# A change to a kernel

A Trainium2 kernel in Tile. Each change is traced through the code before it is run; then its result is given, and at the end why.

## The reference

~~~python
import jax, jax.numpy as jnp
from jax import lax
import numpy as np
D_MODEL = 1024
BATCH = 1
SEQ = 1024
DEPTH = 2
DEC_BATCH = 1
DEC_SEQ = 256
PAST_LEN = 128
GRID_W = 64
N_MEM = 256
D_MIX = 2 * D_MODEL
GROUP_W = D_MIX // 4
HEAD_DIM = 64
N_HEADS = GROUP_W // HEAD_DIM
N_KV_HEADS = 2
Q_PER_KV = N_HEADS // N_KV_HEADS
ROPE_PAIRS = HEAD_DIM // 4
ROPE_THETA = 10000.0
Q_BLOCK = 128
N_FOURIER_GROUPS = 4
FOURIER_W = GROUP_W // N_FOURIER_GROUPS
N_SGU_HEADS = 4
SGU_W = GROUP_W // N_SGU_HEADS
CHUNK = 128
N_MEM_HEADS = 4
MEM_HEAD_DIM = GROUP_W // N_MEM_HEADS
EPS = 1e-6
SPLIT_SIZES = (GROUP_W, N_KV_HEADS * HEAD_DIM, N_KV_HEADS * HEAD_DIM, GROUP_W,
               GROUP_W, GROUP_W, GROUP_W, GROUP_W, GROUP_W, GROUP_W, GROUP_W)
IN_W = sum(SPLIT_SIZES)
SPLIT_POINTS = tuple(int(v) for v in np.cumsum(SPLIT_SIZES)[:-1])
kernel_name = "hybrid_parallel_group_encoder"
def rms_norm(x, g):
    xf = x.astype(jnp.float32)
    y = xf * lax.rsqrt(jnp.mean(xf * xf, axis=-1, keepdims=True) + EPS)
    return (y * g.astype(jnp.float32)).astype(x.dtype)
def axial_rope_tables(S):
    rows = S // GRID_W
    row = jnp.broadcast_to(jnp.arange(rows, dtype=jnp.float32)[:, None], (rows, GRID_W)).reshape(S)
    col = jnp.broadcast_to(jnp.arange(GRID_W, dtype=jnp.float32)[None, :], (rows, GRID_W)).reshape(S)
    inv = ROPE_THETA ** (-jnp.arange(ROPE_PAIRS, dtype=jnp.float32) / ROPE_PAIRS)
    ang = jnp.stack([row[:, None] * inv, col[:, None] * inv], axis=1)
    return jnp.cos(ang), jnp.sin(ang)
def apply_axial_rope(x, cos, sin):
    B, S, H, _ = x.shape
    xr = x.astype(jnp.float32).reshape(B, S, H, 2, 2, ROPE_PAIRS)
    x1, x2 = xr[..., 0, :], xr[..., 1, :]
    c = cos[None, :, None]
    s = sin[None, :, None]
    out = jnp.stack([x1 * c - x2 * s, x2 * c + x1 * s], axis=-2)
    return out.reshape(B, S, H, HEAD_DIM).astype(x.dtype)
def self_attention(q, k, v):
    B, S = q.shape[0], q.shape[1]
    nblk = S // Q_BLOCK
    scale = HEAD_DIM ** -0.5
    qb = q.reshape(B, nblk, Q_BLOCK, N_KV_HEADS, Q_PER_KV, HEAD_DIM).transpose(1, 0, 2, 3, 4, 5)
    def one_block(qblk):
        s = jnp.einsum('bqkgd,bskd->bkgqs', qblk, k, preferred_element_type=jnp.float32) * scale
        p = jax.nn.softmax(s, axis=-1)
        return jnp.einsum('bkgqs,bskd->bqkgd', p.astype(v.dtype), v)
    o = lax.map(one_block, qb)
    return o.transpose(1, 0, 2, 3, 4, 5).reshape(B, S, N_HEADS * HEAD_DIM)
def fourier_mix(a, w_f):
    B, S, _ = a.shape
    ag = a.astype(jnp.float32).reshape(B, S, N_FOURIER_GROUPS, FOURIER_W)
    f = jnp.fft.fft2(ag, axes=(1, 3), norm='ortho').real
    y = jnp.einsum('bsgc,gcd->bsgd', f, w_f.astype(jnp.float32))
    return y.reshape(B, S, GROUP_W).astype(a.dtype)
def spatial_gating(u, vv, v_g, w_s, b_s):
    B, S, _ = u.shape
    vh = rms_norm(vv.reshape(B, S, N_SGU_HEADS, SGU_W), v_g)
    vc = vh.reshape(B, S // CHUNK, CHUNK, N_SGU_HEADS, SGU_W)
    sp = jnp.einsum('hpq,bnqhc->bnphc', w_s, vc) + b_s.T[None, None, :, :, None]
    return u * sp.reshape(B, S, GROUP_W)
def memory_attention(cq, mem, mem_g, w_mem_kv):
    B, S, _ = cq.shape
    kv = rms_norm(mem, mem_g) @ w_mem_kv
    mk, mv = jnp.split(kv, 2, axis=-1)
    M = mem.shape[1]
    mk = mk.reshape(B, M, N_MEM_HEADS, MEM_HEAD_DIM)
    mv = mv.reshape(B, M, N_MEM_HEADS, MEM_HEAD_DIM)
    qh = cq.reshape(B, S, N_MEM_HEADS, MEM_HEAD_DIM)
    s = jnp.einsum('bshd,bmhd->bhsm', qh, mk, preferred_element_type=jnp.float32) * (MEM_HEAD_DIM ** -0.5)
    p = jax.nn.softmax(s, axis=-1)
    o = jnp.einsum('bhsm,bmhd->bshd', p.astype(mv.dtype), mv)
    return o.reshape(B, S, GROUP_W)
def hybrid_layer(x, mem, cos, sin, pre_g, w_in, q_g, k_g, w_f, v_g, w_s, b_s, mem_g, w_mem_kv, w_out, post_g):
    B, S, _ = x.shape
    h = rms_norm(x, pre_g)
    z = h @ w_in
    (aq, ak, av, ag, fa, fg, su, sv, sg, mq, mg) = jnp.split(z, SPLIT_POINTS, axis=-1)
    q = rms_norm(aq.reshape(B, S, N_HEADS, HEAD_DIM), q_g)
    k = rms_norm(ak.reshape(B, S, N_KV_HEADS, HEAD_DIM), k_g)
    v = av.reshape(B, S, N_KV_HEADS, HEAD_DIM)
    q = apply_axial_rope(q, cos, sin)
    k = apply_axial_rope(k, cos, sin)
    o_att = self_attention(q, k, v) * jax.nn.silu(ag)
    o_four = fourier_mix(fa, w_f) * jax.nn.silu(fg)
    o_sgu = spatial_gating(su, sv, v_g, w_s, b_s) * jax.nn.silu(sg)
    o_mem = memory_attention(mq, mem, mem_g, w_mem_kv) * jax.nn.silu(mg)
    o = jnp.concatenate([o_att, o_four, o_sgu, o_mem], axis=-1) @ w_out
    return x + rms_norm(o, post_g)
def trunk(x, mem, pre_norm_g, w_in, q_norm_g, k_norm_g, w_fourier, sgu_norm_g, w_spatial,
          b_spatial, mem_norm_g, w_mem_kv, w_out, post_norm_g):
    cos, sin = axial_rope_tables(x.shape[1])
    for l in range(DEPTH):
        x = hybrid_layer(x, mem, cos, sin, pre_norm_g[l], w_in[l], q_norm_g[l], k_norm_g[l],
                         w_fourier[l], sgu_norm_g[l], w_spatial[l], b_spatial[l],
                         mem_norm_g[l], w_mem_kv[l], w_out[l], post_norm_g[l])
    return x
def setup_inputs(seed: int = 0) -> dict:
    key = jax.random.key(seed)
    ks = jax.random.split(key, 17)
    f32 = jnp.float32
    nrm = lambda k, shp, s: jax.random.normal(k, shp, f32) * s
    gain = lambda k, shp: 1.0 + 0.02 * jax.random.normal(k, shp, f32)
    return {
        "x_prompt": nrm(ks[0], (BATCH, SEQ, D_MODEL), 1.0),
        "x_sample": nrm(ks[1], (DEC_BATCH, DEC_SEQ, D_MODEL), 1.0),
        "mem_prompt": nrm(ks[2], (BATCH, N_MEM, D_MODEL), 1.0),
        "mem_sample": nrm(ks[3], (DEC_BATCH, N_MEM, D_MODEL), 1.0),
        "pre_norm_g": gain(ks[4], (DEPTH, D_MODEL)),
        "w_in": nrm(ks[5], (DEPTH, D_MODEL, IN_W), D_MODEL ** -0.5),
        "q_norm_g": gain(ks[6], (DEPTH, HEAD_DIM)),
        "k_norm_g": gain(ks[7], (DEPTH, HEAD_DIM)),
        "w_fourier": nrm(ks[8], (DEPTH, N_FOURIER_GROUPS, FOURIER_W, FOURIER_W), FOURIER_W ** -0.5),
        "sgu_norm_g": gain(ks[9], (DEPTH, N_SGU_HEADS, SGU_W)),
        "w_spatial": nrm(ks[10], (DEPTH, N_SGU_HEADS, CHUNK, CHUNK), CHUNK ** -0.5),
        "b_spatial": nrm(ks[11], (DEPTH, N_SGU_HEADS, CHUNK), 0.02),
        "mem_norm_g": gain(ks[12], (DEPTH, D_MODEL)),
        "w_mem_kv": nrm(ks[13], (DEPTH, D_MODEL, 2 * GROUP_W), D_MODEL ** -0.5),
        "w_out": nrm(ks[14], (DEPTH, D_MIX, D_MODEL), D_MIX ** -0.5),
        "post_norm_g": gain(ks[15], (DEPTH, D_MODEL)),
    }
def reference(x_prompt, x_sample, mem_prompt, mem_sample, pre_norm_g, w_in, q_norm_g, k_norm_g,
              w_fourier, sgu_norm_g, w_spatial, b_spatial, mem_norm_g, w_mem_kv, w_out, post_norm_g):
    y_prompt = trunk(x_prompt, mem_prompt, pre_norm_g, w_in, q_norm_g, k_norm_g, w_fourier,
                     sgu_norm_g, w_spatial, b_spatial, mem_norm_g, w_mem_kv, w_out, post_norm_g)
    y_sample = trunk(x_sample, mem_sample, pre_norm_g, w_in, q_norm_g, k_norm_g, w_fourier,
                     sgu_norm_g, w_spatial, b_spatial, mem_norm_g, w_mem_kv, w_out, post_norm_g)
    return (y_prompt, y_sample)
_drawn_inputs = setup_inputs
def setup_inputs(seed=0):
    import zlib
    import numpy as np
    out = dict(_drawn_inputs(seed))
    spreads = {}
    factors = {'q_norm_g': 8.0,
     'k_norm_g': 8.0,
     'sgu_norm_g': 3.386,
     'b_spatial': 3.215,
     'mem_norm_g': 8.0}
    for name, (base, spread) in spreads.items():
        noise = np.random.default_rng([zlib.crc32(name.encode()), seed]).standard_normal(out[name].shape)
        drawn = base * np.exp(spread * noise) if base else spread * noise
        out[name] = __import__('jax').numpy.asarray(drawn.astype(out[name].dtype))
    for name, factor in factors.items():
        out[name] = (out[name] * factor).astype(out[name].dtype)
    return out
~~~

## The kernel

This version passes the check below. Parts that the changes do not touch are left out, as marked.

~~~python
from contextlib import ExitStack
import numpy as np
import concourse.bass as bass
import concourse.tile as tile
from concourse import mybir
from concourse._compat import with_exitstack
F32 = mybir.dt.float32
F32R = mybir.dt.float32r
AF = mybir.ActivationFunctionType
ALU = mybir.AluOpType
AX = mybir.AxisListType
P = 128
DEPTH = 2
D = 1024
KC = D // P
SEQ = 1024
DEC = 256
NMEM = 256
NT = (SEQ + DEC) // P
HD = 64
EPS = 1e-6
GROUPS = ((0, 512), (512, 512), (1024, 256))
N_C4, N_C2 = 20, 8
SLAB_SV = (0, 3)
SLAB_SGU = (1, 2, 4, 5)
SLAB_FOUR = (6, 7, 8, 9)
SLAB_MEM = (10, 11, 12, 13)
SLAB_KV, SLAB_Q = 14, (15, 16)
SLAB_AG = (17, 18)
N_SLAB = 19
def group_of(t):
    g = t // 4
    return g, t - 4 * g
class Stream:
    def __init__(self):
        self.now = 0.0
        self.pending = []
        self.n = 0
    def later(self, delay, fn):
        self.n += 1
        self.pending.append((self.now + delay, self.n, fn))
        self.pending.sort(key=lambda e: e[:2])
    def tick(self, cost):
        self.now += cost
        while self.pending and self.pending[0][0] <= self.now:
            self.pending.pop(0)[2]()
    def drain(self):
        while self.pending:
            self.now = max(self.now, self.pending[0][0])
            self.pending.pop(0)[2]()
    def until(self, done):
        while not done():
            self.now = max(self.now, self.pending[0][0])
            self.pending.pop(0)[2]()
# ... lines 55 to 65 left out
):
    nc = tc.nc
    sb = ctx.enter_context(tc.tile_pool(name="sb", bufs=1))
    ps = ctx.enter_context(tc.tile_pool(name="ps", bufs=1, space=bass.MemoryType.PSUM))
    nid = [0]
    def uid(s):
        nid[0] += 1
        return f"{s}{nid[0]}"
    def a16(shape, dt=F32R):
        return sb.tile(shape, dt, tag="a16", bufs=4, name=uid("a16_"))
    def a8(shape, dt=F32R):
        return sb.tile(shape, dt, tag="a8", bufs=2, name=uid("a8_"))
    def c4(shape, dt=F32):
        return sb.tile(shape, dt, tag="c4", bufs=N_C4, name=uid("c4_"))
    def c2(shape, dt=F32):
        return sb.tile(shape, dt, tag="c2", bufs=N_C2, name=uid("c2_"))
    def wr(shape):
        return sb.tile(shape, F32, tag="wr", bufs=3, name=uid("wr_"))
    def ws(shape):
        return sb.tile(shape, F32R, tag="ws", bufs=2, name=uid("ws_"))
    def st(shape, tag="st", bufs=16):
        return sb.tile(shape, F32, tag=tag, bufs=bufs, name=uid("st_"))
    def mm(shape):
        return ps.tile(shape, F32, tag="mm", bufs=4, name=uid("mm_"))
    def s2(shape):
        return ps.tile(shape, F32, tag="s2", bufs=2, name=uid("s2_"))
    def fv(t):
        return t.bitcast(F32)
    S = Stream()
    PASSES = ((0, 0), (0, 1), (1, 0))
    T512, T256, TT = 0.216, 0.109, 0.109
    ident = sb.tile([P, P], F32, name="ident")
    nc.sync.dma_start(ident, c_ident)
    mhalf = sb.tile([P, 8], F32, name="mhalf")
    nc.vector.memset(mhalf, -0.5)
    def dram(name, shape):
        return tc.dram_tile(shape, F32, name=name)
    def bcast(src, n):
        return src.unsqueeze(0).to_broadcast([P, n])
    def split(hi, lo, src):
        nc.scalar.copy(hi, src)
        nc.vector.tensor_tensor(lo, src, fv(hi), ALU.subtract)
    def rstd_of(ss, n, count):
        m = st([P, n])
        nc.gpsimd.tensor_scalar(m, ss, 1.0 / count, EPS, ALU.mult, ALU.add)
        r = st([P, n])
        nc.gpsimd.tensor_tensor(r, m, mhalf[:, :n], ALU.pow)
        return r
    def load_split(src, shape):
        w = ws([P, 2] + shape)
        half = shape[0] // 2
        for i in range(2):
            s = slice(i * half, (i + 1) * half)
            raw = wr([P, half] + shape[1:])
            nc.sync.dma_start(raw, src[:, s])
            split(w[:, 0, s], w[:, 1, s], raw)
        return w
    slabs = []
    for l in range(DEPTH):
        if l == 0:
            slabs += [(("mem", m, i), w_mem_kv[m, i], [KC, 256]) for m in range(DEPTH) for i in range(4)]
        slabs += [(("in", l, i), w_in[l, i], [KC, 256]) for i in range(N_SLAB)]
        slabs += [(("out", l, q, h), w_out[l, q, h], [4, 512]) for q in (2, 1, 3, 0) for h in range(2)]
    held = {}
    nxt = [0]
    def prefetch():
        if nxt[0] < len(slabs):
            key, src, shape = slabs[nxt[0]]
            held[key] = load_split(src, shape)
            nxt[0] += 1
    def slab(*key):
        if key not in held:
            prefetch()
        w = held.pop(key)
        prefetch()
        return w
    def norm_rows(x_sb, gb):
        xs = c4([P, D])
        ss = st([P, 1])
        nc.scalar.activation(xs, x_sb, AF.Square, accum_out=ss)
        r = rstd_of(ss, 1, D)
        nc.vector.scalar_tensor_tensor(xs, x_sb, r, gb, ALU.mult, ALU.mult)
        return xs
    def transpose_rows(xs):
        pt = s2([P, KC, P])
        for k in range(KC):
            nc.tensor.transpose(pt[:, k, :], xs[:, k * P:(k + 1) * P], ident)
        return pt
    class HT:
        def __init__(self):
            self.t = []
            for g, (t0, n) in enumerate(GROUPS):
                alloc = a16 if n == 512 else a8
                self.t.append((alloc([P, KC, n]), alloc([P, KC, n])))
            self.ready = set()
        def put(self, t, xs):
            g, tt = group_of(t)
            hi, lo = self.t[g]
            s = slice(tt * P, (tt + 1) * P)
            pt = transpose_rows(xs)
            nc.scalar.copy(hi[:, :, s], pt)
            nc.vector.tensor_tensor(lo[:, :, s], pt, fv(hi)[:, :, s], ALU.subtract)
            self.ready.add(t)
            S.tick(8 * TT)
        def need(self, t0, t1):
            S.until(lambda: all(t in self.ready for t in range(t0, t1)))
    def proj_cols(w, c, hT, g):
        t0, n = GROUPS[g]
        hT.need(t0 // P, (t0 + n) // P)
        acc = mm([P, 512])
        i = 0
        for k in range(KC):
            for a, b in PASSES:
                nc.tensor.matmul(
                    acc[:, :n], w[:, a, k, c * P:(c + 1) * P], hT.t[g][b][:, k, :],
                    start=i == 0, stop=i == 3 * KC - 1)
                i += 1
        return acc
    def proj_rows(w, t, hT):
        g, tt = group_of(t)
        hT.need(t, t + 1)
        acc = mm([P, 512])
# ... lines 188 to 195 left out
    def cols_cost(g):
        return 24 * (T512 if g < 2 else T256)
    ROWS_COST = 24 * T256
    def gate(acc_ap, out_ap, n):
        nc.scalar.activation(out_ap, acc_ap, AF.Tanh, scale=0.5)
        nc.vector.scalar_tensor_tensor(out_ap, out_ap, 1.0, acc_ap, ALU.add, ALU.mult)
    mk_d = [dram(f"mk{l}", [P, 4, 512]) for l in range(DEPTH)]
    mv_d = [dram(f"mv{l}", [P, 4, 512]) for l in range(DEPTH)]
    def memory_kv(l):
        gb = c4([P, D])
        nc.sync.dma_start(gb, bcast(mem_g[l], D))
        mT = [[c4([P, 2, 512], F32R) for _ in range(4)] for _ in range(2)]
        done = set()
        def put(mt, xs):
            pt = transpose_rows(xs)
            s = slice(mt * P, (mt + 1) * P)
            for k in range(4):
                split(mT[0][k][:, :, s], mT[1][k][:, :, s], pt[:, 2 * k:2 * k + 2, :])
            done.add(mt)
            S.tick(8 * TT)
        for mt in range(4):
            src = mem_prompt if mt < 2 else mem_sample
            x_sb = c4([P, D])
            nc.sync.dma_start(x_sb, src[(mt % 2) * P:(mt % 2 + 1) * P, :])
            xs = norm_rows(x_sb, gb)
            S.later(0 if l == 0 else 6, lambda mt=mt, xs=xs: put(mt, xs))
        yield
        for i in range(2):
            w = slab("mem", l, i)
            S.until(lambda: len(done) == 4)
            for c in range(2):
                acc = mm([P, 512])
                j = 0
                for k in range(KC):
                    for a, b in PASSES:
                        nc.tensor.matmul(acc, w[:, a, k, c * P:(c + 1) * P], mT[b][k // 2][:, k % 2, :],
                                         start=j == 0, stop=j == 3 * KC - 1)
                        j += 1
                o = c2([P, 512])
                nc.scalar.activation(o, acc, AF.Copy, scale=float(P) ** -0.5)
                nc.sync.dma_start(mk_d[l][:, 2 * i + c, :], o)
                S.tick(24 * T512)
                yield
        for i in range(2):
            w = slab("mem", l, 2 + i)
            for mt in range(4):
                acc = mm([P, 512])
                j = 0
                for k in range(KC):
                    for a, b in PASSES:
                        nc.tensor.matmul(acc[:, :256], mT[a][k // 2][:, k % 2, mt * P:(mt + 1) * P], w[:, b, k, :],
                                         start=j == 0, stop=j == 3 * KC - 1)
                        j += 1
                o = c2([P, 256])
                nc.vector.tensor_copy(o, acc[:, :256])
                nc.sync.dma_start(mv_d[l][:, mt, i * 256:(i + 1) * 256], o)
                S.tick(24 * T256)
                yield
    def sgu_pair(l, hT, i, o_d, wsT, bsp, vg):
        w = slab("in", l, SLAB_SV[i])
        vn = []
        for g, (t0, n) in enumerate(GROUPS):
            nt = n // P
            raw = (c4 if g < 2 else c2)([P, nt, 2, P])
            ss = st([P, nt * 2])
            for tt in range(nt):
                acc = proj_rows(w, t0 // P + tt, hT)
                sq = c2([P, 2, P])
                for h in range(2):
                    nc.scalar.activation(sq[:, h, :], acc[:, h * P:(h + 1) * P], AF.Square,
                                         accum_out=ss[:, tt * 2 + h:tt * 2 + h + 1])
                nc.vector.tensor_copy(raw[:, tt].rearrange("p h c -> p (h c)"), acc[:, :256])
                S.tick(ROWS_COST)
            r = rstd_of(ss, nt * 2, P)
            rv = raw.rearrange("p t h c -> p (t h) c")
            nc.vector.tensor_tensor(rv, rv, r.unsqueeze(2).to_broadcast([P, nt * 2, P]), ALU.mult)
            vn.append(raw)
        for h in range(2):
            hh = 2 * i + h
            w = slab("in", l, SLAB_SGU[hh])
            for g, (t0, n) in enumerate(GROUPS):
                nt = n // P
                su = proj_cols(w, 0, hT, g)
                S.tick(cols_cost(g))
                sp = s2([P, 512])
                for tt in range(nt):
                    nc.tensor.matmul(sp[:, tt * P:(tt + 1) * P], vn[g][:, tt, h, :], wsT[:, hh, :],
                                     start=True, stop=True)
                o = c2([P, 512])
                nc.vector.scalar_tensor_tensor(
                    o[:, :n].rearrange("p (t q) -> p t q", q=P),
                    sp[:, :n].rearrange("p (t q) -> p t q", q=P), vg[:, hh:hh + 1],
                    bsp[:, hh, :].unsqueeze(1).to_broadcast([P, nt, P]), ALU.mult, ALU.add)
                nc.vector.tensor_tensor(o[:, :n], o[:, :n], su[:, :n], ALU.mult)
                sg = proj_cols(w, 1, hT, g)
                gt = c2([P, 512])
                gate(sg[:, :n], gt[:, :n], n)
                nc.vector.tensor_tensor(o[:, :n], o[:, :n], gt[:, :n], ALU.mult)
                nc.sync.dma_start(o_d[8 + hh][:, t0:t0 + n], o[:, :n])
                S.tick(cols_cost(g))
    def fourier_setup(l):
        cs = c2([P, 2, P])
        nc.sync.dma_start(cs, c_dft)
        wf = c2([P, 4, P])
        nc.sync.dma_start(wf, w_fourier[l])
        pos = []
        for k1 in range(4):
            raw = wr([P, 2, 2, 256])
            nc.sync.dma_start(raw, c_pos[k1])
            m = [c4([P, 2, 2, 256], F32R) for _ in range(2)]
            split(m[0], m[1], raw)
            pos.append(m)
        cw = [c4([P, 4, 2, P], F32R) for _ in range(2)]
        for q in range(2):
            acc = s2([P, 4, P])
            nc.tensor.matmul(acc.rearrange("p g d -> p (g d)"), cs[:, q, :],
                             wf.rearrange("p g d -> p (g d)"), start=True, stop=True)
            split(cw[0][:, :, q, :], cw[1][:, :, q, :], acc)
        return cw, pos
    def fourier_group(l, hT, h, o_d, cw, pos):
        c = 4 + h
        w = slab("in", l, SLAB_FOUR[h])
        def chan(acc, hi, lo):
            for j, (s, b) in enumerate(((hi, 0), (hi, 1), (lo, 0))):
                nc.tensor.matmul(acc, s, cw[b][:, h].rearrange("p q d -> p (q d)"), start=j == 0, stop=j == 2)
# ... lines 321 to 387 left out
        def pos_even():
            op = s2([P, 4, 256])
            env["op"] = op
            for e in range(2):
                position(op[:, 2 * e, :], [x[:, e] for x in env["even"]], 2 * e)
            S.tick(24 * T256)
# ... lines 394 to 409 left out
        def gate_block(g):
            acc = proj_cols(w, 1, hT, g)
            t0, n = GROUPS[g]
            gate(acc[:, :n], gp[:, t0:t0 + n] if g < 2 else gs, n)
            S.tick(cols_cost(g))
# ... lines 415 to 423 left out
    def memory_setup(l):
        out = []
        for src in (mk_d[l], mv_d[l]):
            hl = []
            for c in range(2):
                raw = wr([P, 2, 512])
                nc.sync.dma_start(raw, src[:, 2 * c:2 * c + 2])
                t = [c4([P, 2, 512], F32R) for _ in range(2)]
                split(t[0], t[1], raw)
                hl.append(t)
            out.append(hl)
        return out
    def memory_head(l, hT, h, o_d, mk, mv):
        w = slab("in", l, SLAB_MEM[h])
        for g in range(3):
            memory_unit(w, hT, h, g, o_d, mk, mv)
    def memory_unit(w, hT, h, g, o_d, mk, mv):
        t0, n = GROUPS[g]
        nt = n // P
        m0 = 0 if g < 2 else 256
        acc = proj_cols(w, 0, hT, g)
# ... lines 445 to 481 left out
        def values(hl):
            acc = mm([P, 512])
            j = 0
            for mt in range(2):
                mi = mt if g < 2 else 2 + mt
                for a, b in PASSES:
                    nc.tensor.matmul(acc[:, :n], mv[mi // 2][a][:, mi % 2, h * P:(h + 1) * P], hl[b][:, mt, :],
                                     start=j == 0, stop=j == 5)
                    j += 1
            o = c2([P, 512])
            nc.vector.tensor_tensor(o[:, :n], acc[:, :n], gt[:, :n], ALU.mult)
            nc.sync.dma_start(o_d[12 + h][:, t0:t0 + n], o[:, :n])
            S.tick(6 * (T512 if g < 2 else T256))
        S.later(0, scores)
    def attention_gates(l, hT):
        ag = [dram(f"ag{l}_{t}", [P, 4, P]) for t in range(NT)]
        for i in range(2):
            w = slab("in", l, SLAB_AG[i])
            for g, (t0, n) in enumerate(GROUPS):
                for h in range(2):
                    acc = proj_cols(w, h, hT, g)
                    o = c2([P, 512])
                    gate(acc[:, :n], o[:, :n], n)
                    for tt in range(n // P):
                        nc.sync.dma_start(ag[t0 // P + tt][:, 2 * i + h, :], o[:, tt * P:(tt + 1) * P])
                    S.tick(cols_cost(g))
        return ag
    def rope_tables(l, g_src, gs_src, scale):
        raw = wr([P, 2, 8, HD])
        nc.sync.dma_start(raw, c_rope)
        gb = st([P, 2, HD], tag="ropeg", bufs=1)
        nc.sync.dma_start(gb[:, 0], bcast(g_src[l], HD))
        nc.sync.dma_start(gb[:, 1], bcast(gs_src[l], HD))
        tab = c4([P, 2, 8, HD])
        for u in range(2):
            nc.vector.scalar_tensor_tensor(
                tab[:, u], raw[:, u], scale,
                gb[:, u].unsqueeze(1).to_broadcast([P, 8, HD]), ALU.mult, ALU.mult)
        return tab
# ... lines 521 to 525 left out
        ss = st([P, nh])
        nc.vector.tensor_reduce(ss, sq, axis=AX.X, op=ALU.add)
# ... lines 528 to 543 left out
        kT = []
# ... lines 545 to 550 left out
        v8 = c4([P, 8, P])
        v2 = c2([P, 2, P])
# ... lines 553 to 571 left out
        q_d = [dram(f"q{l}_{t}", [P, 8, HD]) for t in range(NT)]
# ... lines 573 to 580 left out
    def attention(l, q_d, kT, v8, v2, ag, o_d):
        def prep_q(t):
            q = c2([P, 8, HD])
            nc.sync.dma_start(q, q_d[t])
            qhl = c4([P, 8, 2, HD], F32R)
            split(qhl[:, :, 0, :], qhl[:, :, 1, :], q)
            return qhl
        def turn_q(qhl):
            qT = c4([P, 8, P], F32R)
            for kv in range(2):
                pt = mm([P, 4, P])
                for j in range(4):
                    nc.tensor.transpose(pt[:, j, :], fv(qhl)[:, 4 * kv + j].rearrange("p a d -> p (a d)"), ident)
                if kv == 0:
                    nc.scalar.copy(qT[:, 0:4], pt)
                else:
                    nc.vector.tensor_copy(qT[:, 4:8], pt)
            return qT
        tiles = {}
        def open_tile(t):
            g, _ = group_of(t)
            nk = SEQ if g < 2 else DEC
            gt = c2([P, 4, P])
            nc.sync.dma_start(gt, ag[t])
            alloc = a16 if g < 2 else c4
            tiles[t] = dict(
                nk=nk, gt=gt, rs=st([P, 4, 2], tag="rowsum", bufs=3),
                pt=[alloc([P, nk // P, 4, P], F32) for _ in range(2)])
        def score(t, h):
            g, _ = group_of(t)
            e = tiles[t]
            nk = e["nk"]
            kv, j = h // 4, h % 4
            s = s2([P, 1024])
            for kg in ((0, 1) if g < 2 else (2,)):
                n = GROUPS[kg][1]
                c0 = GROUPS[kg][0] if g < 2 else 0
                for b in range(2):
                    nc.tensor.matmul(s[:, c0:c0 + n], e["qT"][:, h, :], kT[kg][b][:, kv, :],
                                     start=b == 0, stop=b == 1)
            nm = st([P, 1])
            nc.vector.tensor_reduce(nm, s[:, :nk], axis=AX.X, op=ALU.max, negate=True)
            p = c4([P, 1024])
            nc.scalar.activation(p[:, :nk], s[:, :nk], AF.Exp, bias=nm, accum_out=e["rs"][:, j, kv:kv + 1])
            e[h] = p
# ... lines 626 to 651 left out
        def values(t, kt):
# ... lines 653 to 662 left out
            if kt == nkt - 1:
                o = c2([P, 4, P])
                nc.vector.tensor_tensor(o, acc, e["gt"], ALU.mult)
                for j in range(4):
                    nc.sync.dma_start(o_d[j][:, t * P:(t + 1) * P], o[:, j, :])
                del tiles[t]
        qhl = prep_q(0)
        open_tile(0)
        tiles[0]["qT"] = turn_q(qhl)
        score(0, 0)
        work = [(t, h) for t in range(NT) for h in range(8)]
        todo = []
        for i, (t, h) in enumerate(work):
            if h == 2 and t + 1 < NT:
                qhl = prep_q(t + 1)
            if h == 5 and t + 1 < NT:
                open_tile(t + 1)
                tiles[t + 1]["qT"] = turn_q(qhl)
            if i + 1 < len(work):
                score(*work[i + 1])
            if todo:
                todo.pop(0)()
            turn(t, h)
            if h == 7:
                for f in todo:
                    f()
                todo = [lambda t=t: norm_gate(t)]
                nkt = tiles[t]["nk"] // P
                todo += [lambda t=t, kt=kt: values(t, kt) for kt in range(nkt)]
                if nkt == 8:
                    a, b = todo[0], todo[1]
                    todo[0:2] = [lambda a=a, b=b: (a(), b())]
        for f in todo:
            f()
        S.tick(170)
    def rows_of(arr, t):
        return arr[0][t * P:(t + 1) * P, :] if t < 8 else arr[1][(t - 8) * P:(t - 7) * P, :]
    def output(l, o_d, x_src, x_dst, next_g):
        y = [c4([P, D]) for _ in range(NT)]
        gb = gn = hT = None
        for qi, qt in enumerate((2, 1, 3, 0)):
            oT = []
            for g, (t0, n) in enumerate(GROUPS):
                o = (a16 if n == 512 else a8)([P, 2, 4, n])
                for c in range(0, 4, 2):
                    raw = wr([P, 2, n])
                    for cc in range(2):
                        nc.sync.dma_start(raw[:, cc, :], o_d[4 * qt + c + cc][:, t0:t0 + n])
                    nc.scalar.activation(o[:, 0, c:c + 2], raw, AF.Copy, scale=0.5)
                    nc.vector.scalar_tensor_tensor(o[:, 1, c:c + 2], raw, 0.5, fv(o)[:, 0, c:c + 2],
                                                   ALU.mult, ALU.subtract)
                oT.append(o)
            if qi == 3:
                gb = c4([P, D])
                nc.sync.dma_start(gb, bcast(post_g[l], D))
                if next_g is not None:
                    gn = c4([P, D])
                    nc.sync.dma_start(gn, bcast(next_g, D))
            for hf in range(2):
                w = slab("out", l, qt, hf)
                if qi == 3 and hf == 1 and next_g is not None:
                    hT = HT()
                for t in range(NT):
                    g, tt = group_of(t)
                    acc = mm([P, 512])
                    j = 0
                    for c in range(4):
                        for a, b in PASSES:
                            nc.tensor.matmul(acc, oT[g][:, a, c, tt * P:(tt + 1) * P], w[:, b, c, :],
                                             start=j == 0, stop=j == 11)
                            j += 1
                    ys = y[t][:, hf * 512:(hf + 1) * 512]
                    if qi == 0:
                        nc.scalar.copy(ys, acc)
                    else:
                        nc.vector.tensor_tensor(ys, ys, acc, ALU.add)
                    S.tick(12 * T512)
                    if qi < 3 or hf == 0:
                        continue
                    xr = c4([P, D])
                    nc.sync.dma_start(xr, x_src[t])
                    xn = norm_rows(y[t], gb)
                    nc.vector.tensor_tensor(xn, xn, xr, ALU.add)
                    nc.sync.dma_start(x_dst[t], xn)
                    if next_g is not None:
                        xs = norm_rows(xn, gn)
                        S.later(10, lambda t=t, xs=xs: hT.put(t, xs))
        return hT
    xin = [rows_of((x_prompt, x_sample), t) for t in range(NT)]
    xout = [rows_of((y_prompt, y_sample), t) for t in range(NT)]
    xmid = [dram(f"xmid{t}", [P, D]) for t in range(NT)]
    first = memory_kv(0)
    next(first)
    hT = HT()
    gb = None
    for t in range(NT):
        next(first, None)
        if gb is None:
            gb = c4([P, D])
            nc.sync.dma_start(gb, bcast(pre_g[0], D))
        x_sb = c4([P, D])
        nc.sync.dma_start(x_sb, xin[t])
        xs = norm_rows(x_sb, gb)
        S.later(6, lambda t=t, xs=xs: hT.put(t, xs))
    for _ in first:
        pass
    for _ in memory_kv(1):
        pass
    for l in range(DEPTH):
        o_d = [dram(f"o{l}_{c}", [P, SEQ + DEC]) for c in range(16)]
        cst = c4([P, 2, 4, P])
        nc.sync.dma_start(cst[:, 0], w_spatial[l])
        nc.sync.dma_start(cst[:, 1].rearrange("p h q -> p (h q)"), bcast(b_spatial[l], 512))
        vg = st([P, 4], tag="vg", bufs=1)
        nc.sync.dma_start(vg, v_g[l])
        for i in range(2):
            sgu_pair(l, hT, i, o_d, cst[:, 0], cst[:, 1], vg)
        cw, pos = fourier_setup(l)
        for h in range(4):
            fourier_group(l, hT, h, o_d, cw, pos)
        mk, mv = memory_setup(l)
        for h in range(4):
            memory_head(l, hT, h, o_d, mk, mv)
        q_d, kT, v8, v2 = attention_qkv(l, hT)
        ag = attention_gates(l, hT)
        S.drain()
        attention(l, q_d, kT, v8, v2, ag, o_d)
        last = l == DEPTH - 1
        hT = output(l, o_d, xin if l == 0 else xmid, xout if last else xmid, None if last else pre_g[l + 1])
def _constants():
    ident = np.eye(P, dtype=np.float32)
    t = np.arange(SEQ)
    row = (t // 64).astype(np.float32)
    col = (t % 64).astype(np.float32)
    inv = np.float32(10000.0) ** (-np.arange(16, dtype=np.float32) / np.float32(16))
    ang = np.stack([row[:, None] * inv, col[:, None] * inv], axis=1).astype(np.float32)
    cos = np.cos(ang.astype(np.float64))
    sin = np.sin(ang.astype(np.float64))
    ct = np.stack([cos, cos], axis=2).reshape(SEQ, HD)
    sn = np.stack([-sin, sin], axis=2).reshape(SEQ, HD)
    rope = np.stack([ct, sn]).reshape(2, 8, P, HD).transpose(2, 0, 1, 3).astype(np.float32)
    m = np.arange(P)
    a = 2 * np.pi * (np.outer(m, m) % P) / P
    dft = np.stack([np.cos(a), np.sin(a)], axis=1).astype(np.float64) / np.sqrt(P)
    n2 = np.arange(256)
    pos = np.zeros((4, 256, 2, 256))
    for k1 in range(4):
        a = 2 * np.pi * (np.outer(n2, 4 * n2 + k1) % 1024) / 1024
        pos[k1, :, 0] = np.cos(a) / 32
        pos[k1, :, 1] = -np.sin(a) / 32
    pos = pos.reshape(4, 2, P, 2, 256).transpose(0, 2, 1, 3, 4)
    return {"c_ident": ident, "c_rope": rope, "c_dft": dft.astype(np.float32), "c_pos": pos.astype(np.float32)}
def _layout(inputs):
# ... lines 816 to 820 left out
    half = np.arange(128)
# ... lines 822 to 832 left out
    w_in = f["w_in"][:, :, cols.reshape(-1)].reshape(DEPTH, KC, P, N_SLAB, 256).transpose(0, 3, 2, 1, 4)
    rows = np.arange(2048)
    for j in range(4):
        d = np.arange(64)
        rows[128 * j:128 * j + 128] = np.concatenate([64 * j + d, 64 * (j + 4) + d])
    w_out = f["w_out"][:, rows, :].reshape(DEPTH, 4, 4, P, 2, 512).transpose(0, 1, 4, 3, 2, 5)
    w_mem = f["w_mem_kv"].reshape(DEPTH, KC, P, 4, 256).transpose(0, 3, 2, 1, 4)
    sw = np.arange(HD).reshape(2, 2, 16)[:, ::-1].reshape(HD)
    out = {
        "x_prompt": f["x_prompt"][0], "x_sample": f["x_sample"][0],
        "mem_prompt": f["mem_prompt"][0], "mem_sample": f["mem_sample"][0],
        "pre_g": f["pre_norm_g"], "mem_g": f["mem_norm_g"], "post_g": f["post_norm_g"],
        "w_in": w_in, "w_mem_kv": w_mem, "w_out": w_out,
        "q_g": f["q_norm_g"], "q_gs": f["q_norm_g"][:, sw], "k_g": f["k_norm_g"], "k_gs": f["k_norm_g"][:, sw],
        "w_fourier": f["w_fourier"].transpose(0, 2, 1, 3),
        "v_g": f["sgu_norm_g"].transpose(0, 2, 1),
        "w_spatial": f["w_spatial"].transpose(0, 3, 1, 2),
        "b_spatial": f["b_spatial"].reshape(DEPTH, 512),
    }
    out.update(_constants())
    return {k: np.ascontiguousarray(v) for k, v in out.items()}
_OUTS = [((SEQ, D), "float32"), ((DEC, D), "float32")]
def kernel(**inputs):
    import concourse.bacc as _bacc
    from concourse.bass_utils import run_bass_kernel_spmd as _run
    nc = _bacc.Bacc("TRN2", target_bir_lowering=False, num_devices=1, dynamic_dma_scratch_size=1024)
    arrays, args = {}, []
    for name, a in _layout(inputs).items():
        arrays[f"in_{name}_dram"] = a
        args.append(nc.dram_tensor(f"in_{name}_dram", a.shape, mybir.dt.from_np(a.dtype), kind="ExternalInput").ap())
    for i, (shape, dtype) in enumerate(_OUTS):
        dt = mybir.dt.from_np(np.dtype(dtype))
        args.append(nc.dram_tensor(f"out_{i}_dram", shape, dt, kind="ExternalOutput").ap())
    with tile.TileContext(nc) as tc:
        trunk_kernel(tc, *args)
    r = _run(nc, [arrays], core_ids=[0])
    return tuple(r.results[0][f"out_{i}_dram"][None] for i in range(2))
~~~

## The check

Each version is built for the chip and then run in the instruction-level simulator with its race detector on. The run must end, and the outputs must be finite and agree with the reference within bounds. A version can fail by a data race, a semaphore race, a deadlock, NaN or inf, wrong values, a read of memory that it has not written, or a refusal by the build. The simulator fills memory that was never written with NaN and refuses most reads of bytes that still belong to an earlier tile. Tile gives a tile its slot at its first write; tiles of one tag take their slots in the order in which the code first writes them, while other ready work may be reordered; a deadlock over slots is found when the kernel is built.

## Change 1, to the kernel above

~~~diff
--- before.py
+++ after.py
@@ -111,27 +111,37 @@
         r = st([P, n])
         nc.gpsimd.tensor_tensor(r, m, mhalf[:, :n], ALU.pow)
         return r
-    def load_split(src, shape):
+    def load_split(src, shape, gain=None):
         w = ws([P, 2] + shape)
         half = shape[0] // 2
         for i in range(2):
             s = slice(i * half, (i + 1) * half)
             raw = wr([P, half] + shape[1:])
             nc.sync.dma_start(raw, src[:, s])
-            split(w[:, 0, s], w[:, 1, s], raw)
+            if gain is None:
+                split(w[:, 0, s], w[:, 1, s], raw)
+                continue
+            for k in range(half):
+                kk = i * half + k
+                g = gain[:, kk:kk + 1]
+                nc.scalar.activation(w[:, 0, kk], raw[:, k], AF.Copy, scale=g)
+                nc.vector.scalar_tensor_tensor(w[:, 1, kk], raw[:, k], g, fv(w)[:, 0, kk], ALU.mult, ALU.subtract)
         return w
     slabs = []
     for l in range(DEPTH):
+        g = sb.tile([P, KC], F32, name=f"pre_g{l}")
+        nc.sync.dma_start(g, pre_g[l])
+        slabs += [(("in", l, i), w_in[l, i], [KC, 256], g) for i in range(6)]
         if l == 0:
             slabs += [(("mem", m, i), w_mem_kv[m, i], [KC, 256]) for m in range(DEPTH) for i in range(4)]
-        slabs += [(("in", l, i), w_in[l, i], [KC, 256]) for i in range(N_SLAB)]
+        slabs += [(("in", l, i), w_in[l, i], [KC, 256], g) for i in range(6, N_SLAB)]
         slabs += [(("out", l, q, h), w_out[l, q, h], [4, 512]) for q in (2, 1, 3, 0) for h in range(2)]
     held = {}
     nxt = [0]
     def prefetch():
         if nxt[0] < len(slabs):
-            key, src, shape = slabs[nxt[0]]
-            held[key] = load_split(src, shape)
+            key, *args = slabs[nxt[0]]
+            held[key] = load_split(*args)
             nxt[0] += 1
     def slab(*key):
         if key not in held:
@@ -139,11 +149,16 @@
         w = held.pop(key)
         prefetch()
         return w
-    def norm_rows(x_sb, gb):
+    def norm_begin(x_sb):
         xs = c4([P, D])
         ss = st([P, 1])
         nc.scalar.activation(xs, x_sb, AF.Square, accum_out=ss)
-        r = rstd_of(ss, 1, D)
+        return xs, rstd_of(ss, 1, D)
+    def norm_rows(x_sb, gb=None):
+        xs, r = norm_begin(x_sb)
+        if gb is None:
+            nc.vector.tensor_scalar(xs, x_sb, r, None, ALU.mult)
+            return xs
         nc.vector.scalar_tensor_tensor(xs, x_sb, r, gb, ALU.mult, ALU.mult)
         return xs
     def transpose_rows(xs):
@@ -201,7 +216,7 @@
         nc.vector.scalar_tensor_tensor(out_ap, out_ap, 1.0, acc_ap, ALU.add, ALU.mult)
     mk_d = [dram(f"mk{l}", [P, 4, 512]) for l in range(DEPTH)]
     mv_d = [dram(f"mv{l}", [P, 4, 512]) for l in range(DEPTH)]
-    def memory_kv(l):
+    def memory_prep(l, delay):
         gb = c4([P, D])
         nc.sync.dma_start(gb, bcast(mem_g[l], D))
         mT = [[c4([P, 2, 512], F32R) for _ in range(4)] for _ in range(2)]
@@ -218,8 +233,9 @@
             x_sb = c4([P, D])
             nc.sync.dma_start(x_sb, src[(mt % 2) * P:(mt % 2 + 1) * P, :])
             xs = norm_rows(x_sb, gb)
-            S.later(0 if l == 0 else 6, lambda mt=mt, xs=xs: put(mt, xs))
-        yield
+            S.later(delay * (mt + 1), lambda mt=mt, xs=xs: put(mt, xs))
+        return mT, done
+    def memory_kv(l, mT, done, between):
         for i in range(2):
             w = slab("mem", l, i)
             S.until(lambda: len(done) == 4)
@@ -235,9 +251,10 @@
                 nc.scalar.activation(o, acc, AF.Copy, scale=float(P) ** -0.5)
                 nc.sync.dma_start(mk_d[l][:, 2 * i + c, :], o)
                 S.tick(24 * T512)
-                yield
         for i in range(2):
             w = slab("mem", l, 2 + i)
+            if i == 1:
+                between()
             for mt in range(4):
                 acc = mm([P, 512])
                 j = 0
@@ -250,8 +267,7 @@
                 nc.vector.tensor_copy(o, acc[:, :256])
                 nc.sync.dma_start(mv_d[l][:, mt, i * 256:(i + 1) * 256], o)
                 S.tick(24 * T256)
-                yield
-    def sgu_pair(l, hT, i, o_d, wsT, bsp, vg):
+    def sgu_pair(l, hT, i, o_d, wsT, bsp, vg, between=lambda: None):
         w = slab("in", l, SLAB_SV[i])
         vn = []
         for g, (t0, n) in enumerate(GROUPS):
@@ -273,6 +289,8 @@
         for h in range(2):
             hh = 2 * i + h
             w = slab("in", l, SLAB_SGU[hh])
+            if h == 1:
+                between()
             for g, (t0, n) in enumerate(GROUPS):
                 nt = n // P
                 su = proj_cols(w, 0, hT, g)
@@ -493,8 +511,7 @@
             nc.sync.dma_start(o_d[12 + h][:, t0:t0 + n], o[:, :n])
             S.tick(6 * (T512 if g < 2 else T256))
         S.later(0, scores)
-    def attention_gates(l, hT):
-        ag = [dram(f"ag{l}_{t}", [P, 4, P]) for t in range(NT)]
+    def attention_gates(l, hT, ag):
         for i in range(2):
             w = slab("in", l, SLAB_AG[i])
             for g, (t0, n) in enumerate(GROUPS):
@@ -505,7 +522,7 @@
                     for tt in range(n // P):
                         nc.sync.dma_start(ag[t0 // P + tt][:, 2 * i + h, :], o[:, tt * P:(tt + 1) * P])
                     S.tick(cols_cost(g))
-        return ag
+                    yield
     def rope_tables(l, g_src, gs_src, scale):
         raw = wr([P, 2, 8, HD])
         nc.sync.dma_start(raw, c_rope)
@@ -603,7 +620,7 @@
             gt = c2([P, 4, P])
             nc.sync.dma_start(gt, ag[t])
             alloc = a16 if g < 2 else c4
-            tiles[t] = dict(
+            tiles[t].update(
                 nk=nk, gt=gt, rs=st([P, 4, 2], tag="rowsum", bufs=3),
                 pt=[alloc([P, nk // P, 4, P], F32) for _ in range(2)])
         def score(t, h):
@@ -667,17 +684,19 @@
                     nc.sync.dma_start(o_d[j][:, t * P:(t + 1) * P], o[:, j, :])
                 del tiles[t]
         qhl = prep_q(0)
+        yield
+        tiles[0] = dict(qT=turn_q(qhl))
         open_tile(0)
-        tiles[0]["qT"] = turn_q(qhl)
         score(0, 0)
+        yield
         work = [(t, h) for t in range(NT) for h in range(8)]
         todo = []
         for i, (t, h) in enumerate(work):
             if h == 2 and t + 1 < NT:
                 qhl = prep_q(t + 1)
             if h == 5 and t + 1 < NT:
+                tiles[t + 1] = dict(qT=turn_q(qhl))
                 open_tile(t + 1)
-                tiles[t + 1]["qT"] = turn_q(qhl)
             if i + 1 < len(work):
                 score(*work[i + 1])
             if todo:
@@ -692,82 +711,114 @@
                 if nkt == 8:
                     a, b = todo[0], todo[1]
                     todo[0:2] = [lambda a=a, b=b: (a(), b())]
+            yield
         for f in todo:
             f()
-        S.tick(170)
+            yield
     def rows_of(arr, t):
         return arr[0][t * P:(t + 1) * P, :] if t < 8 else arr[1][(t - 8) * P:(t - 7) * P, :]
-    def output(l, o_d, x_src, x_dst, next_g):
-        y = [c4([P, D]) for _ in range(NT)]
-        gb = gn = hT = None
-        for qi, qt in enumerate((2, 1, 3, 0)):
+    def output(l, o_d, x_src, x_dst, next_hT):
+        last = l == DEPTH - 1
+        y = {}
+        gb = None
+        def load_o(qt, pieces=False):
             oT = []
             for g, (t0, n) in enumerate(GROUPS):
-                o = (a16 if n == 512 else a8)([P, 2, 4, n])
+                whole = None
+                if g == 0 or not pieces:
+                    whole = (a16 if n == 512 else a8)([P, 4, 2, n])
+                parts = []
                 for c in range(0, 4, 2):
                     raw = wr([P, 2, n])
                     for cc in range(2):
                         nc.sync.dma_start(raw[:, cc, :], o_d[4 * qt + c + cc][:, t0:t0 + n])
-                    nc.scalar.activation(o[:, 0, c:c + 2], raw, AF.Copy, scale=0.5)
-                    nc.vector.scalar_tensor_tensor(o[:, 1, c:c + 2], raw, 0.5, fv(o)[:, 0, c:c + 2],
-                                                   ALU.mult, ALU.subtract)
-                oT.append(o)
-            if qi == 3:
-                gb = c4([P, D])
-                nc.sync.dma_start(gb, bcast(post_g[l], D))
-                if next_g is not None:
-                    gn = c4([P, D])
-                    nc.sync.dma_start(gn, bcast(next_g, D))
+                    for cc in range(2):
+                        o = whole[:, c + cc] if whole is not None else (c4 if n == 512 else c2)([P, 2, n], F32R)
+                        nc.scalar.activation(o[:, 0], raw[:, cc], AF.Copy, scale=0.5)
+                        nc.vector.scalar_tensor_tensor(o[:, 1], raw[:, cc], 0.5, fv(o)[:, 0],
+                                                       ALU.mult, ALU.subtract)
+                        parts.append(o)
+                oT.append(parts)
+            return oT
+        def product(oT, w, t, hf, first):
+            g, tt = group_of(t)
+            acc = mm([P, 512])
+            j = 0
+            for c in range(4):
+                for a, b in PASSES:
+                    nc.tensor.matmul(acc, oT[g][c][:, a, tt * P:(tt + 1) * P], w[:, b, c, :],
+                                     start=j == 0, stop=j == 11)
+                    j += 1
+            if t not in y:
+                y[t] = c4([P, D])
+            ys = y[t][:, hf * 512:(hf + 1) * 512]
+            if first:
+                nc.scalar.copy(ys, acc)
+            else:
+                nc.vector.tensor_tensor(ys, ys, acc, ALU.add)
+            S.tick(12 * T512)
+        sums = {}
+        halves = [slice(hf * 512, (hf + 1) * 512) for hf in range(2)]
+        def half_done(t, hf):
+            yh = y[t][:, halves[hf]]
+            if hf == 0:
+                sums[t] = st([P, 2], tag="ysum", bufs=6)
+            ss = sums[t]
+            nc.scalar.activation(c2([P, 512]), yh, AF.Square, accum_out=ss[:, hf:hf + 1])
+            if hf == 1:
+                s1 = st([P, 1])
+                nc.gpsimd.tensor_tensor(s1, ss[:, 0:1], ss[:, 1:2], ALU.add)
+                r = rstd_of(s1, 1, D)
+            nc.gpsimd.tensor_tensor(yh, yh, gb[:, halves[hf]], ALU.mult)
+            if hf == 1:
+                xr = c4([P, D])
+                nc.sync.dma_start(xr, x_src[t])
+                S.later(5, lambda: residual(t, xr, r))
+        def residual(t, xr, r):
+            for s in halves:
+                nc.vector.scalar_tensor_tensor(xr[:, s], y[t][:, s], r, xr[:, s], ALU.mult, ALU.add)
+                nc.sync.dma_start(x_dst[t][:, s], xr[:, s])
+            if last:
+                return
+            xs, r2 = norm_begin(xr)
+            S.later(4, lambda: scale(t, xs, xr, r2))
+        def scale(t, xs, xr, r2):
+            nc.scalar.activation(xs, xr, AF.Copy, scale=r2)
+            S.later(3, lambda: hT[0].put(t, xs))
+        hT = next_hT
+        for qt in (2, 1, 3):
+            oT = load_o(qt)
             for hf in range(2):
                 w = slab("out", l, qt, hf)
-                if qi == 3 and hf == 1 and next_g is not None:
-                    hT = HT()
                 for t in range(NT):
-                    g, tt = group_of(t)
-                    acc = mm([P, 512])
-                    j = 0
-                    for c in range(4):
-                        for a, b in PASSES:
-                            nc.tensor.matmul(acc, oT[g][:, a, c, tt * P:(tt + 1) * P], w[:, b, c, :],
-                                             start=j == 0, stop=j == 11)
-                            j += 1
-                    ys = y[t][:, hf * 512:(hf + 1) * 512]
-                    if qi == 0:
-                        nc.scalar.copy(ys, acc)
-                    else:
-                        nc.vector.tensor_tensor(ys, ys, acc, ALU.add)
-                    S.tick(12 * T512)
-                    if qi < 3 or hf == 0:
-                        continue
-                    xr = c4([P, D])
-                    nc.sync.dma_start(xr, x_src[t])
-                    xn = norm_rows(y[t], gb)
-                    nc.vector.tensor_tensor(xn, xn, xr, ALU.add)
-                    nc.sync.dma_start(x_dst[t], xn)
-                    if next_g is not None:
-                        xs = norm_rows(xn, gn)
-                        S.later(10, lambda t=t, xs=xs: hT.put(t, xs))
-        return hT
+                    product(oT, w, t, hf, qt == 2)
+                    yield
+        oT = load_o(0, True)
+        gb = c4([P, D])
+        nc.sync.dma_start(gb, bcast(post_g[l], D))
+        w = [slab("out", l, 0, hf) for hf in range(2)]
+        if not last:
+            hT.append(HT())
+        lead = 3
+        for i in range(NT + lead):
+            if i < NT:
+                product(oT, w[0], i, 0, False)
+                half_done(i, 0)
+            if i >= lead:
+                product(oT, w[1], i - lead, 1, False)
+                half_done(i - lead, 1)
+            yield
     xin = [rows_of((x_prompt, x_sample), t) for t in range(NT)]
     xout = [rows_of((y_prompt, y_sample), t) for t in range(NT)]
     xmid = [dram(f"xmid{t}", [P, D]) for t in range(NT)]
-    first = memory_kv(0)
-    next(first)
     hT = HT()
-    gb = None
     for t in range(NT):
-        next(first, None)
-        if gb is None:
-            gb = c4([P, D])
-            nc.sync.dma_start(gb, bcast(pre_g[0], D))
         x_sb = c4([P, D])
         nc.sync.dma_start(x_sb, xin[t])
-        xs = norm_rows(x_sb, gb)
-        S.later(6, lambda t=t, xs=xs: hT.put(t, xs))
-    for _ in first:
-        pass
-    for _ in memory_kv(1):
-        pass
+        if t == 0:
+            prefetch()
+        xs = norm_rows(x_sb)
+        S.later(0, lambda t=t, xs=xs: hT.put(t, xs))
     for l in range(DEPTH):
         o_d = [dram(f"o{l}_{c}", [P, SEQ + DEC]) for c in range(16)]
         cst = c4([P, 2, 4, P])
@@ -775,20 +826,42 @@
         nc.sync.dma_start(cst[:, 1].rearrange("p h q -> p (h q)"), bcast(b_spatial[l], 512))
         vg = st([P, 4], tag="vg", bufs=1)
         nc.sync.dma_start(vg, v_g[l])
-        for i in range(2):
-            sgu_pair(l, hT, i, o_d, cst[:, 0], cst[:, 1], vg)
-        cw, pos = fourier_setup(l)
+        sgu_pair(l, hT, 0, o_d, cst[:, 0], cst[:, 1], vg)
+        four = []
+        early = lambda: four.extend(fourier_setup(l))
+        prep = []
+        if l == 0:
+            sgu_pair(l, hT, 1, o_d, cst[:, 0], cst[:, 1], vg, lambda: prep.extend(memory_prep(0, 6)))
+            m1 = memory_prep(1, 9)
+            memory_kv(0, *prep, lambda: None)
+            memory_kv(1, *m1, early)
+        else:
+            sgu_pair(l, hT, 1, o_d, cst[:, 0], cst[:, 1], vg, early)
+        cw, pos = four
         for h in range(4):
             fourier_group(l, hT, h, o_d, cw, pos)
         mk, mv = memory_setup(l)
         for h in range(4):
             memory_head(l, hT, h, o_d, mk, mv)
         q_d, kT, v8, v2 = attention_qkv(l, hT)
-        ag = attention_gates(l, hT)
-        S.drain()
-        attention(l, q_d, kT, v8, v2, ag, o_d)
+        ag = [dram(f"ag{l}_{t}", [P, 4, P]) for t in range(NT)]
+        att = attention(l, q_d, kT, v8, v2, ag, o_d)
+        for i, _ in enumerate(attention_gates(l, hT, ag)):
+            if i == 5:
+                S.drain()
+            if i >= 8:
+                next(att)
         last = l == DEPTH - 1
-        hT = output(l, o_d, xin if l == 0 else xmid, xout if last else xmid, None if last else pre_g[l + 1])
+        out_hT = []
+        out = output(l, o_d, xin if l == 0 else xmid, xout if last else xmid, out_hT)
+        with tc.manual_schedule(engines={mybir.EngineType.PE}):
+            for i, _ in enumerate(att):
+                if i >= 61 and i % 2 == 1:
+                    next(out)
+        for _ in out:
+            pass
+        hT = out_hT[0] if out_hT else None
+    S.drain()
 def _constants():
     ident = np.eye(P, dtype=np.float32)
     t = np.arange(SEQ)
@@ -841,7 +914,7 @@
     out = {
         "x_prompt": f["x_prompt"][0], "x_sample": f["x_sample"][0],
         "mem_prompt": f["mem_prompt"][0], "mem_sample": f["mem_sample"][0],
-        "pre_g": f["pre_norm_g"], "mem_g": f["mem_norm_g"], "post_g": f["post_norm_g"],
+        "pre_g": f["pre_norm_g"].reshape(DEPTH, KC, P).transpose(0, 2, 1), "mem_g": f["mem_norm_g"], "post_g": f["post_norm_g"],
         "w_in": w_in, "w_mem_kv": w_mem, "w_out": w_out,
         "q_g": f["q_norm_g"], "q_gs": f["q_norm_g"][:, sw], "k_g": f["k_norm_g"], "k_gs": f["k_norm_g"][:, sw],
         "w_fourier": f["w_fourier"].transpose(0, 2, 1, 3),
@@ -863,7 +936,7 @@
     for i, (shape, dtype) in enumerate(_OUTS):
         dt = mybir.dt.from_np(np.dtype(dtype))
         args.append(nc.dram_tensor(f"out_{i}_dram", shape, dt, kind="ExternalOutput").ap())
-    with tile.TileContext(nc) as tc:
+    with tile.TileContext(nc, schedule_with_timeline_sim=True) as tc:
         trunk_kernel(tc, *args)
     r = _run(nc, [arrays], core_ids=[0])
     return tuple(r.results[0][f"out_{i}_dram"][None] for i in range(2))
~~~

### Trace

1. The diff, hunk by hunk.
- `load_split` takes `gain`; it writes `w` (tag ws) per k with a [P,1] scale. Two `pre_g{l}` tiles [P,8] are added, the slab list is reordered, and `prefetch` unpacks `*args`.
- `norm_begin` is split out of `norm_rows`; `gb` becomes optional.
- `memory_kv` becomes `memory_prep` plus a plain function with a `between` hook. `sgu_pair` gains `between`.
- `attention_gates` and `attention` become generators; `turn_q` precedes `open_tile`.
- `output` is a generator: `load_o`, `product`, `half_done`, `residual`, `scale` (a16, a8, c4, c2, wr, ws, st, mm, s2 through `put`, new tag ysum with 6).
- The driver interleaves gates, attention and output, with `manual_schedule` for PE and a final `S.drain()`.
- `_layout` permutes `pre_g`; the context gets `schedule_with_timeline_sim=True`.

2. Does the gain reach the right rows? `pre_g` becomes `reshape(DEPTH, KC, P).transpose(0, 2, 1)`, so element [l][p][k] is gain 128k+p. `w_in` is reshaped to `(DEPTH, KC, P, ...)`, so row 128k+p sits at partition p, chunk k. In `load_split`, half=4: i=0,k=0 gives kk=0; i=1,k=0 gives kk=4; the last is kk=7. `raw[:, k]` holds chunk i*4+k. The same scalar is used in hi and lo, so hi+lo = raw*g. `norm_rows(x_sb)` applies only r, and z is unchanged mathematically. Only "in" slabs carry g. The scale is a [P,1] fp32 SBUF operand, which the Trainium skill's ScalarE page allows as a per-partition pointer. Each `pre_g{l}` is written by DMA before any `prefetch`. If both tiles shared one slot, layer 1's DMA would only wait for layer 0's slab loads, none of which needs it.

3. Does the slab order match the calls? List: in 0..5, mem(0,0..3), mem(1,0..3), in 6..18, out 2,1,3,0. Calls for l=0: SV 0, SGU 1,2, SV 3, SGU 4,5, then `memory_kv(0)`, `memory_kv(1)`, fourier 6..9, memory 10..13, KV/Q 14..16 (calls in omitted lines), AG 17,18, out. For l=1 the mem part is absent on both sides. The `prefetch()` at t==0 leaves in(0,0) in `held`.

4. SBUF: a16 4x16, a8 2x8, c4 20x4, c2 8x2, wr 3x4 and ws 2x16 KiB total 220 KiB = 225280 bytes. Limit 229376 less scratch 1024 leaves about 2,900. Small tiles on the visible lines: ident 512, mhalf 32, ropeg 512, vg 16, rowsum 96, st 16x32=512, together 1680. New: pre_g 2x32=64 and ysum 6x8=48, or 192 if rounded to 32 bytes each. With vg rounded too, that is 1952 at most on the visible lines. It fits on the visible shapes.

5. c4 during memory work, l=0. `memory_prep(0,6)` runs at h==1 of the second pair: cst 1, raw 2, gb 1, xs 4, mT 8 = 16. Puts fall due at 6, 12, 18, 24; that h loop ticks 5.18x4+2.6x2 = 25.9, so all four run there. `memory_prep(1,9)` follows: mT0 8, gb, x_sb, xs 4 = 14. Its first put falls inside `memory_kv(0)` (ticks total 42). Is 8+4+8 too much? It is exactly 20, and `transpose_rows` reads xs0 before the splits write mT1; gb and x_sb have no later readers. It fits. In `memory_kv(1)` the hook runs `fourier_setup`: mT1 8 + pos 8 + cw 2 = 18. For l=1 the hook meets cst 1 + raw 2 + 10 = 13.

6. Start: ten xs plus an x_sb is 11 c4. The puts have delay 0; the first `need` pops put(0), whose `S.tick` runs the rest nested. `until` rechecks `done` before touching `pending[0]`, so an empty list is not indexed.

7. Gates against attention. Twelve yields: slab 0 gives i=0..5, slab 1 g0 6,7, g1 8,9, g2 10,11. The drain at i==5 precedes attention. i=8: `prep_q(0)`. i=9: `turn_q`, `open_tile(0)` reads `ag[0]`, whose four columns were written at i=0,1,6,7. The two a16 `pt` tiles need hT slots for g0,g1; their last readers are at i≤9, and `pt` is filled by `turn` (partly left out) from i=10. `ag[8]`, `ag[9]` are complete at i=11, long before `open_tile(8)`. `tiles[t].update` finds the dict made just before.

8. Attention against output. Four `next` calls consumed both preludes and work 0,1, so the enumeration's i=61 is work 63 = (7,7). There the last entry of the old `todo` is popped, ending values(6) and freeing its two a16. `load_o(2)` takes two a16 beside tile 7's two: 4 of 4. Tiles 8 and 9 put `pt` in c4. It reads o_d[8..11], written by the SGU. Work 63,65,...,79 give nine steps, the final todo of three items one more: ten products, so `load_o(1)` comes after attention has ended. `load_o(0)` reads o_d[0..3] later still.
PE keeps code order here. Could a mm slot close a cycle? `values` holds one acc over several calls, while `product` opens and drains one at a time. Slots come from a free pool, so a long-held acc does not block a rotation. `turn` and part of `values` are left out; visible code shows no more than acc, product and `turn_q`. c4 at work 79: y 9, pt9 2, qT, p's and perhaps pt8, under 20 on visible lines.

9. Final phase slots. ws has 2. `w = [slab(...) for hf in range(2)]`: w[0] and w[1] fill both, and the second call for l=0 also prefetches in(1,0), a third tile. Is this a deadlock? Its first write waits for w[0]'s release, at `product(oT, w[0], 9, 0)`. That product needs oT, w[0], mm and y, none behind the third tile; no wr or ws tile is requested in that loop. The ACT writes are merely not ready, and other ready ACT work goes ahead. It costs a wait, not a cycle.

10. Final a16: oT g0 takes 1; the HT wants 4. put(0) writes g0 hi and lo. The fourth slot is first needed by put(4); oT g0's last read is w[1], t=3, at i=6. y[4] is finished at i=7, before its put. a8: g2 pieces are c2, so both slots serve HT. c4: y 10 + g1 pieces 4 + gb 1 = 15. xr(0) makes 16, xr(1) 17; residual(0), 5 µs on at about one iteration (5.2), frees y0 as xs0 arrives; scale frees xr. The peak is about 18. c2: 4 pieces plus the Square scratch. ysum: live for i=t..t+3, four of 6.

11. Values. `half_done(t,0)` squares yh before GpSimd multiplies by gb; half 1 is disjoint. hf=1 adds into the other columns. r comes from s1 over 1024. `residual` gives y*gb*r + x, as `x + rms_norm(o, post_g)` requires. Only the layout of `whole` changed: `[P, 4, 2, n]` indexed `[:, c+cc]` gives [P,2,n], matching `[:, a, ...]`. `scale` overwrites the Square junk in xs before the transposes. GpSimd touches SBUF only. Lambdas capture locals of each call. The final `S.drain()` issues layer 1's pending residuals, without which rows would be missing; layer 0's are forced by `hT.need`.

12. Weighing. No certain fault was found. The riskiest access is the third ws tile while w[0] and w[1] are live, closed by `product(oT, w[0], i, 0, False)`, which depends on nothing behind it. Next is the c4 peak of 20 in `memory_kv(0)`, closed by xs0's reads preceding mT1's writes. Residual doubt lies in `manual_schedule`, the timeline option and the omitted mm and c4 users. The forecast is a pass.

Verdict before the run: it passes the check (chance of passing: 80 in 100).

### Result

The version passed the check.

## Why change 1 passed

A near version produced NaN or inf:

~~~text
output 0 (1, 1024, 1024): relative error 4.641e-06 (under 2e-2 is asked for); farthest at (0, 129, 518): 1.8372091054916382 for 1.8370931148529053
output 1 (1, 256, 1024): relative error nan (under 2e-2 is asked for); farthest at (0, 0, 0): nan for -1.9701716899871826; 262144 of 262144 elements are not finite
~~~

From that version to this one:

~~~diff
--- before.py
+++ after.py
@@ -862,4 +862,5 @@
             pass
         hT = out_hT[0] if out_hT else None
+    S.drain()
 def _constants():
     ident = np.eye(P, dtype=np.float32)
~~~

The easiest place to break is the end of layer 1. `half_done` does not store the row tile itself; for the store it only queues `S.later(5, lambda: residual(t, xr, r))`, and a queued function emits no instruction until `tick`, `until` or `drain` pops it. That rule comes from the code of `Stream`.

Each `product` ticks 12 x 0.216 = 2.592. Tile 7 is queued at i=10; the products at i=11 and i=12 add 5.184, so its residual is popped. Tile 8 is queued at i=11 and gets only 2.592 more. Tile 9 is queued at i=12 and gets nothing. Both stay pending when `for _ in out` ends, and in layer 1 no later `need` or `tick` follows. The final `S.drain()` pops them and emits `nc.sync.dma_start(x_dst[t][:, s], xr[:, s])`.

The near version lacks only that line. `rows_of` maps tiles 8 and 9 to `y_sample`, 2 x 128 x 1024 = 262144 elements, exactly the number reported not finite. Output 0 covers tiles 0 to 7 and agreed. The unwritten output kept the simulator's NaN fill.

In layer 0 the next layer's `hT.need` forces `residual`, `scale` and `put`. Before the change, `output` stored `xn` directly and deferred only `hT.put`, so nothing was left over.

On a chip. No chip run of this version is shown, and a pass in the simulator leaves that open.

The trace in hindsight. The forecast was right. Step 11 decided it: "The final `S.drain()` issues layer 1's pending residuals, without which rows would be missing". It did not count which tiles; the near run shows they are 8 and 9. Steps 7 and 8 rested partly on left-out lines of `turn` and `values`, and steps 8 and 9 on how the builder orders PE and ACT work. The pass settles that no slot cycle arose over the third ws tile, the c4 peak of 20 or the mm tiles, and that `manual_schedule` and the timeline option were accepted.

To carry over. When a change moves an output store into a deferred queue, sum the ticks after the last enqueue on the final layer, and check that something empties the queue before the kernel function returns.
